# A change to a kernel

A Trainium2 kernel in Tile. Each change is traced through the code before it is run; then its result is given, and at the end why.

## The reference

~~~python
import jax, jax.numpy as jnp
from jax import lax
import numpy as np
D_MODEL = 1024
BATCH = 1
SEQ = 1024
DEPTH = 1
CHUNK = 64
POOL_GROUPS = 4
POOL_WINDOWS = (2, 4, 8, 16)
POOL_WIDTH = D_MODEL // 2
POOL_GROUP_DIM = POOL_WIDTH // POOL_GROUPS
SB_HEAD_DIM = 64
SB_HEADS = D_MODEL // 128
SB_WIDTH = SB_HEADS * SB_HEAD_DIM
SB_BLOCK = 128
MEM_LEN = 256
X_HEADS = 4
X_HEAD_DIM = D_MODEL // 16
X_WIDTH = X_HEADS * X_HEAD_DIM
N_BRANCHES = 3
D_FF = -(-8 * D_MODEL // (3 * 256)) * 256
RMS_EPS = 1e-6
IN_WIDTH = POOL_WIDTH + 3 * SB_WIDTH + X_WIDTH + N_BRANCHES * D_MODEL
kernel_name = "hybrid_pool_stickbreak_memx_block"
def rmsnorm(x, g):
    xf = x.astype(jnp.float32)
    y = xf * lax.rsqrt(jnp.mean(xf * xf, axis=-1, keepdims=True) + RMS_EPS) * g.astype(jnp.float32)
    return y.astype(x.dtype)
def pool_mixer(p, w_mix, scale):
    b, s, _ = p.shape
    pg = p.astype(jnp.float32).reshape(b, s, POOL_GROUPS, POOL_GROUP_DIM)
    c = jnp.concatenate([jnp.zeros((b, 1, POOL_GROUPS, POOL_GROUP_DIM), jnp.float32),
                         jnp.cumsum(pg, axis=1)], axis=1)
    windows = jnp.array(POOL_WINDOWS, jnp.int32)
    t1 = jnp.arange(1, s + 1, dtype=jnp.int32)[:, None]
    lo = jnp.maximum(t1 - windows[None, :], 0)
    g_idx = jnp.arange(POOL_GROUPS, dtype=jnp.int32)[None, :]
    c_lo = c[:, lo, g_idx]
    count = jnp.minimum(t1, windows[None, :]).astype(jnp.float32)
    mixed = (c[:, 1:] - c_lo) / count[None, :, :, None] - pg
    mixed = mixed.astype(p.dtype)
    y = jnp.einsum('bsgc,gcd->bsgd', mixed, w_mix)
    return y.reshape(b, s, POOL_WIDTH) * scale
def stick_breaking_attention(q, k, v):
    b, s, h, dh = q.shape
    nb = s // SB_BLOCK
    scale = 1.0 / float(np.sqrt(dh))
    kf = k.astype(jnp.float32).transpose(0, 2, 1, 3)
    vf = v.astype(jnp.float32).transpose(0, 2, 1, 3)
    qb = q.astype(jnp.float32).transpose(0, 2, 1, 3).reshape(b, h, nb, SB_BLOCK, dh)
    qb = qb.transpose(2, 0, 1, 3, 4)
    key_pos = jnp.arange(s, dtype=jnp.int32)[None, :]
    def one_block(args):
        q_blk, bi = args
        z = jnp.einsum('bhqd,bhkd->bhqk', q_blk, kf) * scale
        qpos = bi * SB_BLOCK + jnp.arange(SB_BLOCK, dtype=jnp.int32)[:, None]
        mask = key_pos < qpos
        log1m = jnp.where(mask, jax.nn.log_sigmoid(-z), 0.0)
        excl = lax.cumsum(log1m, axis=3, reverse=True) - log1m
        a = jnp.where(mask, jnp.exp(jax.nn.log_sigmoid(z) + excl), 0.0)
        return jnp.einsum('bhqk,bhkd->bhqd', a, vf)
    out = lax.map(one_block, (qb, jnp.arange(nb, dtype=jnp.int32)))
    out = out.transpose(1, 0, 3, 2, 4).reshape(b, s, h * dh)
    return out.astype(q.dtype)
def memory_cross_attention(q, mem_n, w_mem_kv):
    b, s = q.shape[:2]
    m = mem_n.shape[1]
    kv = (mem_n @ w_mem_kv).reshape(b, m, 2, X_HEADS, X_HEAD_DIM)
    mk, mv = kv[:, :, 0], kv[:, :, 1]
    scores = jnp.einsum('bshd,bmhd->bhsm', q.astype(jnp.float32), mk.astype(jnp.float32))
    p = jax.nn.softmax(scores / float(np.sqrt(X_HEAD_DIM)), axis=-1)
    out = jnp.einsum('bhsm,bmhd->bshd', p, mv.astype(jnp.float32))
    return out.reshape(b, s, X_WIDTH).astype(q.dtype)
def setup_inputs(seed: int = 0) -> dict:
    key = jax.random.key(seed)
    ks = jax.random.split(key, 20)
    f32 = jnp.float32
    def nrm(k, shape, fan_in):
        return jax.random.normal(k, shape, f32) * (fan_in ** -0.5)
    def gain(k, shape):
        return 1.0 + 0.02 * jax.random.normal(k, shape, f32)
    L = DEPTH
    return {
        "x": jax.random.normal(ks[0], (BATCH, SEQ, D_MODEL), f32),
        "mem": jax.random.normal(ks[1], (BATCH, MEM_LEN, D_MODEL), f32),
        "norm_mix_pre": gain(ks[2], (L, D_MODEL)),
        "w_in": nrm(ks[3], (L, D_MODEL, IN_WIDTH), D_MODEL),
        "w_pool_mix": nrm(ks[4], (L, POOL_GROUPS, POOL_GROUP_DIM, POOL_GROUP_DIM), POOL_GROUP_DIM),
        "pool_scale": gain(ks[5], (L, POOL_WIDTH)),
        "w_pool_o": nrm(ks[6], (L, POOL_WIDTH, D_MODEL), POOL_WIDTH),
        "w_sb_o": nrm(ks[7], (L, SB_WIDTH, D_MODEL), SB_WIDTH),
        "norm_mem": gain(ks[8], (L, D_MODEL)),
        "w_mem_kv": nrm(ks[9], (L, D_MODEL, 2 * X_WIDTH), D_MODEL),
        "w_x_o": nrm(ks[10], (L, X_WIDTH, D_MODEL), X_WIDTH),
        "w_out": nrm(ks[11], (L, D_MODEL, D_MODEL), D_MODEL),
        "norm_mix_post": gain(ks[12], (L, D_MODEL)),
        "norm_ffn_pre": gain(ks[13], (L, D_MODEL)),
        "w_ffn_in": nrm(ks[14], (L, D_MODEL, 2 * D_FF), D_MODEL),
        "w_ffn_out": nrm(ks[15], (L, D_FF, D_MODEL), D_FF),
        "norm_ffn_post": gain(ks[16], (L, D_MODEL)),
    }
def reference(x, mem, norm_mix_pre, w_in, w_pool_mix, pool_scale, w_pool_o, w_sb_o,
              norm_mem, w_mem_kv, w_x_o, w_out, norm_mix_post, norm_ffn_pre,
              w_ffn_in, w_ffn_out, norm_ffn_post):
    b, s, d = x.shape
    h = x
    for l in range(DEPTH):
        n = rmsnorm(h, norm_mix_pre[l])
        proj = n @ w_in[l]
        o0 = POOL_WIDTH
        o1 = o0 + 3 * SB_WIDTH
        o2 = o1 + X_WIDTH
        p_in = proj[..., :o0]
        qkv = proj[..., o0:o1].reshape(b, s, 3, SB_HEADS, SB_HEAD_DIM)
        xq = proj[..., o1:o2].reshape(b, s, X_HEADS, X_HEAD_DIM)
        gates = jax.nn.sigmoid(proj[..., o2:].astype(jnp.float32)).reshape(b, s, N_BRANCHES, d)
        y_pool = pool_mixer(p_in, w_pool_mix[l], pool_scale[l]) @ w_pool_o[l]
        y_sb = stick_breaking_attention(qkv[:, :, 0], qkv[:, :, 1], qkv[:, :, 2]) @ w_sb_o[l]
        mem_n = rmsnorm(mem, norm_mem[l])
        y_x = memory_cross_attention(xq, mem_n, w_mem_kv[l]) @ w_x_o[l]
        merged = (gates[:, :, 0] * y_pool.astype(jnp.float32)
                  + gates[:, :, 1] * y_sb.astype(jnp.float32)
                  + gates[:, :, 2] * y_x.astype(jnp.float32)).astype(h.dtype)
        h = h + rmsnorm(merged @ w_out[l], norm_mix_post[l])
        n2 = rmsnorm(h, norm_ffn_pre[l])
        gu = n2 @ w_ffn_in[l]
        ff = (jax.nn.silu(gu[..., :D_FF]) * gu[..., D_FF:]) @ w_ffn_out[l]
        h = h + rmsnorm(ff, norm_ffn_post[l])
    return h
_drawn_inputs = setup_inputs
def setup_inputs(seed=0):
    import zlib
    import numpy as np
    out = dict(_drawn_inputs(seed))
    spreads = {}
    factors = {'norm_mix_pre': 2.971,
     'pool_scale': 11.564,
     'norm_mem': 8.0,
     'norm_mix_post': 3.515,
     'norm_ffn_pre': 3.311,
     'norm_ffn_post': 17.547}
    for name, (base, spread) in spreads.items():
        noise = np.random.default_rng([zlib.crc32(name.encode()), seed]).standard_normal(out[name].shape)
        drawn = base * np.exp(spread * noise) if base else spread * noise
        out[name] = __import__('jax').numpy.asarray(drawn.astype(out[name].dtype))
    for name, factor in factors.items():
        out[name] = (out[name] * factor).astype(out[name].dtype)
    return out
~~~

## The kernel

This version passes the check below. Parts that the changes do not touch are left out, as marked.

~~~python
from contextlib import ExitStack
import concourse.bass as bass
import concourse.tile as tile
from concourse import mybir
from concourse.masks import make_identity
from concourse._compat import with_exitstack
F32 = mybir.dt.float32
F32R = mybir.dt.float32r
AF = mybir.ActivationFunctionType
ALU = mybir.AluOpType
PSUM = bass.MemoryType.PSUM
P = 128
D = 1024
KT = D // P
S = 1024
C = 512
NC = S // C
MEM = 256
NH = 8
HD = 64
XH = 4
DFF = 2816
NFF = DFF // P
EPS = 1e-6
SCALE = 0.125
LEAD = 8
HOLD = 3
EARLY = 3
PAIRED = 6
FILL_FIRST = 4
FILL_LAST = 8
TB = C // P
G_PRE, G_MEM, G_FPRE, G_POOL = 0, 8, 16, 24
@with_exitstack
def hybrid_block(
    ctx: ExitStack,
    tc: tile.TileContext,
    x: bass.AP,
    x_rows: bass.AP,
    mem: bass.AP,
    gains: bass.AP,
    post: bass.AP,
    w_pool: bass.AP,
    w_pool_l: bass.AP,
    w_q: bass.AP,
    w_k: bass.AP,
    w_v: bass.AP,
    w_xq: bass.AP,
    w_gate: bass.AP,
    w_mix: bass.AP,
    w_pool_o: bass.AP,
    w_sb_o: bass.AP,
    w_mk: bass.AP,
    w_mv: bass.AP,
    w_x_o: bass.AP,
    w_out: bass.AP,
    w_ffn_in: bass.AP,
    w_ffn_out: bass.AP,
    out: bass.AP,
):
    nc = tc.nc
    const = ctx.enter_context(tc.tile_pool(name="const", bufs=1))
    act = ctx.enter_context(tc.tile_pool(name="act", bufs=32))
    wpool = ctx.enter_context(tc.tile_pool(name="w", bufs=6))
    ap_ = ctx.enter_context(tc.tile_pool(name="a", bufs=16))
    b1p = ctx.enter_context(tc.tile_pool(name="b1", bufs=8))
    b2p = ctx.enter_context(tc.tile_pool(name="b2", bufs=8))
    cp = ctx.enter_context(tc.tile_pool(name="c", bufs=12))
    dp = ctx.enter_context(tc.tile_pool(name="d", bufs=6))
    rp = ctx.enter_context(tc.tile_pool(name="r", bufs=4))
    small = ctx.enter_context(tc.tile_pool(name="small", bufs=3))
    dram = ctx.enter_context(tc.tile_pool(name="dram", bufs=1, space=bass.MemoryType.DRAM))
    pa = ctx.enter_context(tc.tile_pool(name="pa", bufs=3, space=PSUM))
    pz = ctx.enter_context(tc.tile_pool(name="pz", bufs=2, space=PSUM))
    pt = ctx.enter_context(tc.tile_pool(name="pt", bufs=2, space=PSUM))
    pv = ctx.enter_context(tc.tile_pool(name="pv", bufs=1, space=PSUM))
    def t_act():
        return act.tile([P, C], F32R, tag="act", name="act")
    def t_a(dt=F32):
        return ap_.tile([P, C], dt, tag="a", name="a")
    def t_b1(dt=F32):
        return b1p.tile([P, C], dt, tag="b1", name="b1")
    def t_b2(dt=F32):
        return b2p.tile([P, C], dt, tag="b2", name="b2")
    def t_c(dt=F32):
        return cp.tile([P, C + 16], dt, tag="c", name="c")
    def t_d(dt=F32):
        return dp.tile([P, C + 16], dt, tag="d", name="d")
    def t_g():
        return small.tile([P, C], F32, tag="g", name="g", bufs=2)
    def t_r(dt=F32):
        return rp.tile([P, C + 16], dt, tag="r", name="r")
    def load(dst, src, queue=nc.sync):
        if dst.dtype == F32R and queue is not nc.gpsimd:
            dst, src = dst.bitcast(F32), src.bitcast(F32)
        tc.keep_in_program_order(queue.dma_start(dst, src))
    def ps_a():
        return pa.tile([P, C], F32, tag="pa", name="pa")
    def ps_z():
        return pz.tile([P, C], F32, tag="pz", name="pz")
    def ps_t():
        return pt.tile([P, C], F32, tag="pt", name="pt")
    def ps_v():
        return pv.tile([P, C], F32, tag="pv", name="pv")
    g_sb = const.tile([P, 28], F32, name="g_sb")
    nc.gpsimd.dma_start(g_sb, gains)
    ident = const.tile([P, P], F32, name="ident")
    make_identity(nc, ident)
    ones = const.tile([P, P], F32, name="ones")
    nc.vector.memset(ones, 1.0)
    mhalf = const.tile([P, 4], F32, name="mhalf")
    nc.vector.memset(mhalf, -0.5)
    zero = const.tile([P, 1], F32, name="zero")
    nc.vector.memset(zero, 0.0)
    warm = const.tile([P, 1], F32, name="warm")
# ... lines 116 to 119 left out
    rcnt = const.tile([P, 16], F32, name="rcnt")
    for k in range(16):
        nc.gpsimd.memset(rcnt[:, k : k + 1], 1.0 / (16 - k))
    def gain(base, k):
        return g_sb[:, base + k : base + k + 1]
    def split(src, n=C, lo=nc.vector, into=None):
        ws = wpool.tile([P, C], F32, tag="ws", name="ws", bufs=3)
        load(ws[:, :n], src)
        if into is None:
            wh = wpool.tile([P, C], F32R, tag="wh", name="wh", bufs=5)
            wl = wpool.tile([P, C], F32R, tag="wl", name="wl", bufs=5)
        else:
            wh, wl = into(), into()
        with tc.high_priority():
            nc.scalar.copy(wh[:, :n], ws[:, :n])
            lo.tensor_sub(wl[:, :n], ws[:, :n], wh[:, :n].bitcast(F32))
        return wh, wl
    def mm3(ps, lh, ll, rh, rl, first, last, onto=False):
        nc.tensor.matmul(ps, lh, rh, start=first, stop=False, skip_group_check=onto)
        nc.tensor.matmul(ps, lh, rl, start=False, stop=False, skip_group_check=onto)
        nc.tensor.matmul(ps, ll, rh, start=False, stop=last, skip_group_check=onto)
    def split_ps(hi, lo, ps):
        nc.scalar.copy(hi, ps)
        nc.vector.tensor_sub(lo, ps, hi.bitcast(F32))
    def inv_root(v, n):
        r = small.tile([P, 4], F32, tag="rc", name="rc")
        nc.gpsimd.tensor_tensor(r[:, :n], v[:, :n], mhalf[:, :n], ALU.pow)
        return r
    def rms_rows(ssum, width, pc, dst):
# ... lines 149 to 153 left out
        v = small.tile([P, 4], F32, tag="rv", name="rv")
        nc.vector.tensor_scalar(v[:, :nb], pc[:, :nb], 1.0 / D, EPS, ALU.mult, ALU.add)
        r = inv_root(v, nb)
        diag = t_r()
        for b in range(nb):
            nc.vector.tensor_scalar(
# ... lines 160 to 166 left out
    xgl = [[None] * NC for _ in range(KT)]
    ssum = [t_r()[:, :C] for _ in range(NC)]
    pp = [[ps_a(), ps_a()], [ps_a(), ps_z()], [ps_z(), ps_v()], [None, None]]
    w_units = [None] * KT
    def pool_step(k):
        wh, wl = w_units[k]
        for g in range(3):
            for c in range(NC):
                gs = slice(g * P, (g + 1) * P)
                mm3(pp[g][c], wh[:, gs], wl[:, gs], xgh[k][c], xgl[k][c], k == 0, k == KT - 1)
    xs = []
    for k in range(KT):
        for c in range(NC):
            if c == 0:
                xr = act.tile([P, C], F32, tag="act", name="act")
                xs.append(xr)
            else:
                xr = t_d()[:, :C]
            load(xr, x[k, c])
            if c == 0:
                w_units[k] = split(w_pool[k], 3 * P)
            nc.scalar.activation(xgh[k][c], xr, AF.Copy, scale=gain(G_PRE, k))
            xgl[k][c] = (t_b1 if k < 4 else t_b2)(F32R)
            nc.vector.scalar_tensor_tensor(
                xgl[k][c], xr, gain(G_PRE, k), xgh[k][c].bitcast(F32), ALU.mult, ALU.subtract
# ... lines 192 to 200 left out
    HK = KT // 2
    A = {n: [None] * HK for n in ("11", "12", "21", "22", "S1", "S2", "S3", "S4")}
    def parts(src, hi, lo, eng=nc.vector):
        nc.scalar.copy(hi, src)
        eng.tensor_sub(lo, src, hi.bitcast(F32))
        return hi, lo
    def normed_x(k, c, t, kept=False):
        if not kept:
            load(t, x[k, c])
        nc.vector.scalar_tensor_tensor(t, t, gain(G_PRE, k), rbc[c], ALU.mult, ALU.mult)
        return t
# ... lines 212 to 216 left out
    for q in range(4):
        h, l = t_act(), t_act()
        for i in range(2):
            k, s = 2 * q + i, slice(i * MEM, (i + 1) * MEM)
# ... lines 221 to 230 left out
    for c in range(NC):
        rb = t_r()[:, :C]
        rms_rows(ssum[c], C, pc[:, c * TB : (c + 1) * TB], rb)
        rbc.append(rb)
        pool_step(4 + c)
        if c == 1:
            first_mk = [split(w_mk[0, half]) for half in range(2)]
            first_gate = [t_g(), t_g()]
            for half in range(2):
                load(first_gate[half], w_gate[KT, half])
        else:
            for q in range(HK):
                A["11"][q] = parts(normed_x(q, 0, xs[q], True), t_act(), t_act())
    for q in range(4):
        sq = t_c()[:, :C]
# ... lines 246 to 253 left out
    for q in range(HK):
        A["12"][q] = parts(normed_x(q + HK, 0, xs[q + HK], True), t_act(), t_act())
    raw_d = [
        [dram.tile([P, C], F32, name=f"raw{g}{c}") for c in range(NC)] for g in range(4)
    ]
    pp[3] = [ps_a(), ps_a()]
    def keep_raw(g, c):
        t = t_c()[:, :C]
        nc.scalar.copy(t, pp[g][c])
        nc.gpsimd.dma_start(raw_d[g][c], t)
# ... lines 264 to 273 left out
    def project(src, m, cs=range(NC), lo=nc.vector, ps=ps_a):
        accs = {c: ps() for c in cs}
        for half in range(2):
            wh, wl = split(src[m, half], lo=lo)
            for c in cs:
                for q in range(4):
                    k, qs = half * 4 + q, slice(q * P, (q + 1) * P)
                    ah, al = A[("1", "2")[c] + ("1", "2")[half]][q]
                    mm3(accs[c], wh[:, qs], wl[:, qs], ah, al, k == 0, k == KT - 1)
        return accs
    def stack_k(ps, n, hi, lo):
        nc.scalar.copy(hi[0][:HD, :n], ps[:HD, :n])
        nc.scalar.copy(hi[1][HD:, :n], ps[HD:, :n])
        nc.vector.tensor_sub(lo[0][:HD, :n], ps[:HD, :n], hi[0][:HD, :n].bitcast(F32))
        nc.vector.tensor_sub(lo[1][HD:, :n], ps[HD:, :n], hi[1][HD:, :n].bitcast(F32))
        for t in (hi, lo):
            nc.gpsimd.dma_start(t[0][HD:, :n], t[0][:HD, :n])
            nc.gpsimd.dma_start(t[1][:HD, :n], t[1][HD:, :n])
    def split_v(ps, n_heads, dst, scale=None):
        v = dst.rearrange("p (a b d) -> p a b d", b=4, d=HD)[:, : n_heads // 2]
        pv_ = ps[:, : n_heads * HD].rearrange("p (a b d) -> p a b d", b=2, d=HD)
        if scale is None:
            nc.scalar.copy(v[:, :, 0:4:3, :], pv_)
            nc.vector.tensor_sub(v[:, :, 1:3, :], pv_, v[:, :, 0:4:3, :].bitcast(F32))
# ... lines 298 to 304 left out
    def add_halves(ps, n, e, dst):
        own, other = (slice(0, HD), slice(HD, P)) if e == 0 else (slice(HD, P), slice(0, HD))
        t = small.tile([P, MEM], F32, tag="t", name="t", bufs=2)
        nc.scalar.copy(t[own, :n], ps[other, :n])
        nc.vector.tensor_add(dst[own], ps[own, :n], t[own, :n])
    mkh = [t_c(F32R)[:, :C] for _ in range(2)]
    mkl = [t_c(F32R)[:, :C] for _ in range(2)]
    for p in range(2):
# ... lines 313 to 320 left out
        mk = small.tile([P, MEM], F32, tag="t", name="t", bufs=2)
        nc.vector.tensor_mul(mk, pk[:, :MEM], rmb[:, :MEM])
        stack_k(mk, MEM, hi, lo)
    mv = [t_c(F32R)[:, :C] for _ in range(2)]
    pmv = [ps_a(), ps_a()]
    for q in range(4):
        wh, wl = split(w_mv[q])
        for i in range(2):
            k, s = 2 * q + i, slice(i * MEM, (i + 1) * MEM)
            for b in range(2):
                bs = slice(b * P, (b + 1) * P)
                mm3(
                    pmv[b][:, :MEM], mnh[k][:, bs], mnl[k][:, bs], wh[:, s], wl[:, s],
                    k == 0, k == KT - 1,
                )
    for b in range(2):
        split_v(pmv[b], XH, mv[b], rm[:, b : b + 1])
    def w_parts(u, lo=nc.vector):
        wh = wpool.tile([P, C], F32R, tag="wh", name="wh", bufs=5)
        wl = wpool.tile([P, C], F32R, tag="wl", name="wl", bufs=5)
        return parts(u, wh, wl, lo)
    def product(ps, w, a, first=False):
        wh, wl = w
        for q in range(HK):
            qs = slice(q * P, (q + 1) * P)
            ah, al = A[a][q]
            mm3(ps, wh[:, qs], wl[:, qs], ah, al, first and q == 0, q == HK - 1, not first)
    def copied(ps):
        t = t_c()[:, :C]
        nc.scalar.copy(t, ps)
        return t
    def aside():
        if background:
            background.pop(0)()
    background = []
    def quarters(src, m):
        raw = [[None, None], [None, None]]
        for h, i in ((0, 0), (1, 0), (0, 1), (1, 1)):
            raw[h][i] = t_b2()
            load(raw[h][i], src[m + i, h])
        return raw
    def opening(raw, sink, other=ps_a):
        (b11, b12), (b21, b22) = raw
        X, Y = ps_a(), other()
        product(X, w_parts(b11), "11", True)
        p1 = copied(X)
        product(Y, w_parts(b21), "12", True)
        nc.vector.tensor_add(p1, Y, p1)
        sink(0, 0, p1)
        return X
    def pairs(jobs, raws=None):
        raws = raws or [jobs[0][0]()]
        ahead = len(raws)
        opened = [opening(raws[j], jobs[j][1], (ps_a, ps_z)[j]) for j in range(ahead)]
        for j, (_, sink) in enumerate(jobs):
            (b11, b12), (b21, b22) = raws[j]
            if len(raws) == j + 1 < len(jobs):
                raws.append(jobs[j + 1][0]())
            X, Y = opened[j], ps_a()
            t = b11
            nc.vector.tensor_sub(t, b12, t)
            product(Y, w_parts(t), "S1", True)
            s5 = copied(Y)
            aside()
            nc.vector.tensor_sub(t, b22, t)
            product(X, w_parts(t), "S2")
            s2 = copied(X)
            product(Y, w_parts(b22), "S4")
            nc.vector.tensor_add(s2, Y, s2)
            sink(0, 1, s2)
            aside()
            nc.vector.tensor_sub(b12, b22, b12)
            product(X, w_parts(b12), "S3")
            nc.vector.tensor_add(s5, X, s5)
            sink(1, 1, s5)
            nc.vector.tensor_sub(b21, b21, t)
            if len(opened) == j + 1 < len(jobs):
                opened.append(opening(raws[j + 1], jobs[j + 1][1]))
            product(X, w_parts(b21), "22")
            sink(1, 0, X)
            aside()
    gated = [
        [[dram.tile([P, C], F32, name=f"gt{b}{m}{c}") for c in range(NC)] for m in range(KT)]
        for b in range(3)
    ]
    def to_gate(b, m):
        def sink(c, i, t):
            u = t_g() if c == 1 and i == 0 else t
            nc.scalar.activation(u, t, AF.Sigmoid)
            nc.gpsimd.dma_start(gated[b][m + i][c], u)
        return sink
    gate_accs = {}
    def gate_step(t, half, c, w):
        wh, wl = w
        if half == 0:
            gate_accs[t, c] = ps_a()
        for q in range(HK):
            qs = slice(q * P, (q + 1) * P)
            ah, al = A[("1", "2")[c] + ("1", "2")[half]][q]
            mm3(
                gate_accs[t, c], wh[:, qs], wl[:, qs], ah, al,
                half == 0 and q == 0, half == 1 and q == HK - 1,
            )
        if half == 1:
            gt = t_g()
            nc.scalar.activation(gt, gate_accs.pop((t, c)), AF.Sigmoid)
            nc.gpsimd.dma_start(gated[t // KT][t % KT][c], gt)
    def early(m):
        for half in range(2):
            w = w_parts(first_gate[half]) if m == 0 else split(w_gate[KT + m, half])
            gate_step(KT + m, half, 0, w)
    early(0)
    sums, a22 = [None] * HK, [None] * HK
    for q in range(HK):
        room = t_d if q < 3 else t_r
        sums[q], a22[q] = normed_x(q, 1, room()[:, :C]), normed_x(q + HK, 1, room()[:, :C])
        nc.vector.tensor_add(sums[q], sums[q], a22[q])
        A["S1"][q] = parts(sums[q], t_act(), t_act())
    xq_raws = [quarters(w_xq, 0)]
    early(1)
    xq_raws.append(quarters(w_q, 0))
    early(2)
    for q in range(HK):
        nc.vector.tensor_sub(sums[q], sums[q], xs[q])
        A["S2"][q] = parts(sums[q], t_a(F32R), t_a(F32R))
    for q in range(HK):
        u = xs[q + HK]
        nc.vector.tensor_sub(u, u, sums[q])
        A["S4"][q] = parts(u, t_a(F32R), t_a(F32R))
    for q in range(HK):
        nc.vector.tensor_sub(sums[q], a22[q], sums[q])
        A["S3"][q] = parts(sums[q], t_b1(F32R), t_b1(F32R))
    for q in range(HK):
        A["22"][q] = parts(a22[q], t_act(), t_act())
    def part_tiles(name, n):
        return [
            [[dram.tile([P, C], F32R, name=f"{name}{p}{c}{i}") for i in range(2)] for c in range(NC)]
            for p in range(n)
        ]
    xq_d, q_d, k_d = part_tiles("xq", 2), part_tiles("q", 4), part_tiles("k", 4)
    def to_parts(dst, m):
        def sink(c, i, t):
            hi, lo = parts(t, t_d(F32R)[:, :C], t_d(F32R)[:, :C])
            for u, d in zip((hi, lo), dst[m + i][c]):
                nc.gpsimd.dma_start(d, u)
        return sink
    def stacked(dst, src, e):
        r = slice(e * HD, (e + 1) * HD)
        load(dst[:HD], src[e][r])
        load(dst[HD:], src[1 - e][r])
    def twice(dst, src, e):
        for half in (slice(0, HD), slice(HD, P)):
            load(dst[half], src[e * HD : (e + 1) * HD])
    xo_d = [
        [[dram.tile([P, C], F32R, name=f"xo{p}{c}{i}") for i in range(2)] for c in range(NC)]
        for p in range(2)
    ]
    def scores(h, t2):
        if t2 == 0:
            xq[h] = [t_r(F32R)[:, :C] for _ in range(NC)]
            for c in range(NC):
                stacked(xq[h][c], xq_d[h // 2][c], h % 2)
        ms = slice(h % 2 * MEM, (h % 2 + 1) * MEM)
        z, ew = ps_z(), t_c()[:, :C]
        st = small.tile([P, 8], F32, tag="st", name="st")
        for i in range(2):
            b, zs = 2 * (t2 % 2) + i, slice(i * MEM, (i + 1) * MEM)
            q = xq[h][t2 // 2][:, b * P : (b + 1) * P]
            nc.tensor.matmul(z[:, zs], q, mkh[h // 2][:, ms], start=True, stop=False)
            nc.tensor.matmul(z[:, zs], q, mkl[h // 2][:, ms], start=False, stop=True)
            nc.vector.reduce_max(st[:, i : i + 1], z[:, zs], axis=mybir.AxisListType.X)
# ... lines 492 to 503 left out
    def recalled(h, ew, dst):
        ptr = ps_t()
        for i in range(2):
            for b in range(2):
# ... lines 508 to 511 left out
                )
        ah, al = t_d(F32R)[:, :C], t_d(F32R)[:, :C]
        split_ps(ah, al, ptr)
        po = ps_v()
# ... lines 516 to 525 left out
    def recall(n):
        def step():
            h, t2 = units[n]
            if n == 0:
                ready[0] = scores(*units[0])
            if n % 8 == 0:
                xo[:] = [t_g() for _ in range(NC)]
            if n + 1 < len(units):
                ready[n + 1] = scores(*units[n + 1])
            recalled(h, ready.pop(n), xo[t2 // 2][:, (t2 % 2) * MEM : (t2 % 2 + 1) * MEM])
            if n % 8 == 7:
                for c in range(NC):
                    oh, ol = parts(xo[c], t_d(F32R)[:, :C], t_d(F32R)[:, :C])
                    nc.gpsimd.dma_start(xo_d[h // 2][c][0], oh)
                    nc.gpsimd.dma_start(xo_d[h // 2][c][1], ol)
        return step
    ph = [[None] * NC for _ in range(4)]
    pl = [[None] * NC for _ in range(4)]
    ph_d = part_tiles("ph", 4)
    def pooled(g, c):
        def step():
            win = 2 << g
            p_in = t_c()
            load(p_in[:, :C], raw_d[g][c])
            if c == 1:
                nc.vector.memset(p_in[:, C:], 0.0)
            else:
                load(p_in[:, C:], raw_d[g][1][:, :16])
                nc.vector.tensor_mul(p_in[:, C:], p_in[:, C:], rbc[1][:, :16])
            nc.vector.tensor_mul(p_in[:, :C], p_in[:, :C], rbc[c])
            s = p_in
            step_, width = 1, C + 16
            while step_ < win:
                width -= step_
                nxt = t_c()
                nc.vector.tensor_add(nxt[:, :width], s[:, :width], s[:, step_ : step_ + width])
                s = nxt
                step_ *= 2
            e = slice(C - win + 1, C)
            if c == 1:
                fix = small.tile([P, 16], F32, tag="fix", name="fix")
                nc.vector.tensor_mul(fix[:, : win - 1], s[:, e], rcnt[:, 17 - win :])
            mixed = s[:, :C]
            nc.vector.scalar_tensor_tensor(
                mixed, mixed, 1.0 / win, p_in[:, :C], ALU.mult, ALU.subtract
            )
            if c == 1:
                nc.vector.tensor_sub(mixed[:, e], fix[:, : win - 1], p_in[:, e])
            mh, ml = parts(mixed, t_d(F32R)[:, :C], t_d(F32R)[:, :C])
            pm = ps_v()
            gs = slice(g * P, (g + 1) * P)
            mm3(pm, mix_h[:, gs], mix_l[:, gs], mh, ml, True, True)
            hi, lo = t_d(F32R)[:, :C], t_d(F32R)[:, :C]
            nc.scalar.activation(hi, pm, AF.Copy, scale=gain(G_POOL, g))
            nc.vector.scalar_tensor_tensor(
                lo, pm, gain(G_POOL, g), hi.bitcast(F32), ALU.mult, ALU.subtract
            )
            for t, d in zip((hi, lo), ph_d[g][c]):
                nc.gpsimd.dma_start(d, t)
        return step
    heads = {}
    def fetch(p, c):
        if c == 0:
            heads[p] = [[[None] * NC for _ in range(2)] for _ in range(3)]
        qst, kh, kl = heads[p]
        for e in range(2):
            for tiles in (qst, kh, kl):
                tiles[e][c] = t_c(F32R)[:, :C]
            stacked(qst[e][c], q_d[p][c], e)
            twice(kl[e][c], k_d[p][c][1], e)
            twice(kh[e][c], k_d[p][c][0], e)
        if p % 2 == 0 and c == 1:
            for j in range(KT - 1, -1, -1):
                v = v_sb[j][p // 2] = t_a(F32R)
                load(v, v_d[j][p // 2])
    mix_h, mix_l = split(w_mix)
    v_sb = [[None, None] for _ in range(KT)]
    v_d = [
        [dram.tile([P, C], F32R, name=f"v{j}{h}") for h in range(2)] for j in range(KT)
    ]
    def second_q():
        background.extend(recall(n) for n in range(len(units)))
        background.extend(pooled(g, c) for g in range(4) for c in (1, 0))
        background.append(lambda: fetch(0, 0))
        return quarters(w_q, 2)
    pairs(
        [
            (None, to_parts(xq_d, 0)),
            (None, to_parts(q_d, 0)),
            (second_q, to_parts(q_d, 2)),
        ],
        xq_raws,
    )
    pairs([(lambda m=m: quarters(w_k, m), to_parts(k_d, m)) for m in (0, 2)])
    W = C // 2
    raw = [[[None, None], [None, None]], [[None, None], [None, None]]]
    for h, i in ((0, 0), (1, 0), (0, 1), (1, 1)):
        for j in range(2):
            raw[h][i][j] = t_b2()
            for q in range(2):
                load(
# ... lines 627 to 629 left out
    def v_product(banks, ws, a, first=False):
        for b in range(TB):
            ps = banks[b // 2][:, (b % 2) * W : (b % 2 + 1) * W]
            bs = slice(b * P, (b + 1) * P)
            for k in range(HK):
                ah, al = A[a][k]
                wh, wl = ws[k // 2]
                qs = slice((k % 2) * W, (k % 2 + 1) * W)
                mm3(
                    ps, ah[:, bs], al[:, bs], wh[:, qs], wl[:, qs],
                    first and k == 0 and b % 2 == 0, k == HK - 1, not first or b % 2 == 1,
                )
    def two(us):
        return [w_parts(u) for u in us]
    def to_values(c, i, ts):
        for b in range(TB):
            t = t_d(F32R)[:, :C]
            split_v(ts[b // 2][:, (b % 2) * W : (b % 2 + 1) * W], 4, t)
            nc.gpsimd.dma_start(v_d[c * TB + b][i], t)
    def sub2(dst, x_, y_):
        for j in range(2):
            nc.vector.tensor_sub(dst[j], x_[j], y_[j])
    (b11, b12), (b21, b22) = raw
    X, Y = [ps_a(), ps_a()], [ps_a(), ps_z()]
    v_product(Y, two(b21), "12", True)
    p2 = [copied(t) for t in Y]
    aside()
    v_product(X, two(b11), "11", True)
    for i in range(2):
        nc.vector.tensor_add(p2[i], X[i], p2[i])
    to_values(0, 0, p2)
    aside()
    sub2(b11, b12, b11)
    v_product(Y, two(b11), "S1", True)
    s5 = [copied(t) for t in Y]
    aside()
    sub2(b11, b22, b11)
    v_product(X, two(b11), "S2")
    s2 = [copied(t) for t in X]
    aside()
    v_product(Y, two(b22), "S4")
    for i in range(2):
        nc.vector.tensor_add(s2[i], Y[i], s2[i])
    to_values(0, 1, s2)
    aside()
    sub2(b12, b22, b12)
    v_product(X, two(b12), "S3")
    for i in range(2):
        nc.vector.tensor_add(s5[i], X[i], s5[i])
    to_values(1, 1, s5)
    aside()
    sub2(b21, b21, b11)
    v_product(X, two(b21), "22")
    to_values(1, 0, X)
    pairs([(lambda m=m: quarters(w_gate, m), to_gate(0, m)) for m in range(0, PAIRED, 2)])
    while background:
        aside()
    for q in range(HK):
        u = normed_x(q, 1, t_d()[:, :C])
        A["21"][q] = parts(u, t_act(), t_act())
    later = [
        (b * KT + m, half, c)
        for b in range(3)
        for m in range(PAIRED if b == 0 else 0, KT)
        for half in range(2)
        for c in range(1 if b == 1 and m < EARLY else 0, NC)
    ]
    gate_units = list(dict.fromkeys((t, half) for t, half, _ in later))
    gate_w = {}
    def gate_load():
        if gate_units:
            t, half = gate_units.pop(0)
            ws = wpool.tile([P, C], F32, tag="ws", name="ws", bufs=3)
            load(ws, w_gate[t, half])
            gate_w[t, half] = ws
    def fill(n):
        for _ in range(n):
            t, half, c = later.pop(0)
            if gate_w[t, half].__class__ is not tuple:
                gate_w[t, half] = w_parts(gate_w[t, half])
                gate_load()
            gate_step(t, half, c, gate_w[t, half])
    for _ in range(3):
        gate_load()
    def sticks(qst, kh, kl, t2, e):
        att = {}
        carry = {}
        for c in range(t2 // 2, NC):
            rows = {}
            for i in (2 * t2, 2 * t2 + 1):
                qb = qst[e][i // 4][:, (i % 4) * P : (i % 4 + 1) * P]
                lo = (i % 4) * P if c == i // 4 else 0
                z = ps_z()
                nc.tensor.matmul(z[:, lo:], qb, kl[e][c][:, lo:], start=True, stop=False)
                nc.tensor.matmul(z[:, lo:], qb, kh[e][c][:, lo:], start=False, stop=True)
                sg, rest = t_b2(), t_a()
                nc.scalar.activation(rest[:, lo:], z[:, lo:], AF.Sigmoid, scale=-SCALE)
                nc.scalar.activation(sg[:, lo:], z[:, lo:], AF.Sigmoid, scale=SCALE)
                if c == i // 4:
                    for t, at, fill in ((rest, lo, 1.0), (sg, lo, 0.0)):
                        nc.gpsimd.affine_select(
                            t[:, at : at + P], t[:, at : at + P], [[1, P]], ALU.is_gt, fill,
                            base=0, channel_multiplier=-1,
                        )
                rows[i] = lo, sg, rest
            for i, (lo, sg, rest) in rows.items():
                ex = t_r()
                start = 1.0 if c == i // 4 else carry[i][:, C : C + 1]
                if c == i // 4:
                    nc.gpsimd.memset(ex[:, lo : lo + 1], 1.0)
                else:
                    nc.gpsimd.tensor_copy(ex[:, lo : lo + 1], start)
                nc.vector.tensor_tensor_scan(
                    ex[:, lo + 1 : C + 1], rest[:, lo:], zero.broadcast_to([P, C - lo]), start,
                    ALU.mult, ALU.add,
                )
# ... lines 746 to 750 left out
    def values(t2, e, h, att, dst):
        po = ps_v()
        for j2 in range(t2, 4):
# ... lines 754 to 756 left out
            for j in (2 * j2 + 1, 2 * j2):
                rows = [i for i in (2 * t2, 2 * t2 + 1) if j >= i]
                for n, i in enumerate(rows):
# ... lines 760 to 763 left out
                    )
                blocks.append((j, col, len(rows) * P))
                col += len(rows) * P
            ah, al = t_d(F32R), t_d(F32R)
            split_ps(ah[:, :col], al[:, :col], ptr[:, :col])
            for n, (j, at, wd) in enumerate(blocks):
                vs = v_sb[j][h // 4][:, (h % 4) * P : (h % 4 + 1) * P]
                last = j2 == 3 and n == 1
                nc.tensor.matmul(
                    po[:, :wd], vs, al[:, at : at + wd], start=j2 == t2 and n == 0, stop=False
                )
                nc.tensor.matmul(po[:, :wd], vs, ah[:, at : at + wd], start=False, stop=last)
        add_halves(po, MEM, e, dst)
    fill(FILL_FIRST)
    inside = len(later) - FILL_LAST
    done = filled = 0
    share = [15, 11, 7, 3]
# ... lines 781 to 783 left out
    def stick_unit(p, t2, e):
        if (t2, e) == (0, 0):
            fetch(p, 1)
        if (t2, e) == (2, 0) and p < 3:
            fetch(p + 1, 0)
        return sticks(*heads[p], t2, e)
    ahead = stick_unit(*units[0])
    for n, (p, t2, e) in enumerate(units):
        att = ahead
        if n + 1 < len(units):
            ahead = stick_unit(*units[n + 1])
        if e == 0 and t2 == 0:
            for c in range(NC):
                o_sb[p][c] = t_b1()
# ... lines 798 to 803 left out
    def w_merge(m):
        x_unit = split(w_x_o[m // 2], lo=nc.gpsimd) if m % 2 == 0 else merge_w[-1][0]
        merge_w.append(
            (x_unit, split(w_sb_o[m], lo=nc.gpsimd), split(w_pool_o[m], lo=nc.gpsimd))
        )
    merge_w = []
    fill(len(later))
    for c in range(NC):
        for g in range(4):
# ... lines 813 to 819 left out
    for c in range(NC):
        for p in range(4):
            oh[p][c] = t_c(F32R)[:, :C]
            ol[p][c] = t_c(F32R)[:, :C] if c == 0 else t_b2(F32R)
            nc.scalar.copy(oh[p][c], o_sb[p][c])
            nc.vector.tensor_sub(ol[p][c], o_sb[p][c], oh[p][c].bitcast(F32))
# ... lines 826 to 834 left out
    for m in range(KT):
        if m + 1 < KT:
            w_merge(m + 1)
        else:
            early = [split(w_out[0, k], lo=nc.gpsimd) for k in range(2)]
        (xwh, xwl), (wh, wl), (pwh, pwl) = merge_w[m]
        for c in range(NC):
# ... lines 842 to 850 left out
            for q in range(2):
                qs = slice(q * 256 + (m % 2) * P, q * 256 + (m % 2 + 1) * P)
                xh, xl = xo[2 * c + q]
                mm3(px, xwh[:, qs], xwl[:, qs], xh, xl, q == 0, q == 1)
            gt = [t_d()[:, :C] for _ in range(3)]
            for b in range(3):
                load(gt[b], gated[b][m][c])
# ... lines 858 to 861 left out
            nc.vector.tensor_add(gt[1], gt[1], gt[2])
            mgh[m][c], mgl[m][c] = t_act(), t_act()
            nc.scalar.copy(mgh[m][c], gt[1])
            nc.vector.tensor_sub(mgl[m][c], gt[1], mgh[m][c].bitcast(F32))
    def mean_squares(st, v, n):
        nc.gpsimd.tensor_tensor(v[:, :n], st[:, :n], st[:, n : 2 * n], ALU.add)
        nc.gpsimd.tensor_scalar(v[:, :n], v[:, :n], EPS, None, ALU.add)
    hid_d = [[dram.tile([P, C], F32, name=f"hid{t}{h}") for h in range(2)] for t in range(KT)]
# ... lines 870 to 872 left out
    for c in range(NC):
        st = small.tile([P, 8], F32, tag="st1", name="st1")
        for h in range(2):
            ps = [ps_a(), ps_a(), ps_a(), ps_v()] if h == 0 else [ps_z(), ps_z(), ps_t(), ps_t()]
            for k in range(KT):
                wh, wl = early[k] if c == h == 0 and k < 2 else split(w_out[h, k], lo=nc.gpsimd)
                if c == 0 and k == 4:
                    g_post[0][h] = t_r()[:, :C]
                    load(g_post[0][h], post[0:1, h * C : (h + 1) * C].broadcast_to([P, C]))
                for b in range(TB):
                    bs = slice(b * P, (b + 1) * P)
                    mm3(ps[b], mgh[k][c][:, bs], mgl[k][c][:, bs], wh, wl, k == 0, k == KT - 1)
            for b in range(TB):
                t = hid[c * TB + b][h] = t_a()
                nc.vector.tensor_mul(t, ps[b], g_post[0][h])
                sq = t_d()[:, :C]
                nc.scalar.activation(
                    sq, ps[b], AF.Square, scale=1.0 / 32, accum_out=st[:, h * TB + b : h * TB + b + 1]
                )
        v = small.tile([P, 4], F32, tag="rv", name="rv")
        mean_squares(st, v, TB)
        r = inv_root(v, TB)
        st = small.tile([P, 8], F32, tag="st1", name="st1")
        for b in range(TB):
            for h in range(2):
# ... lines 898 to 900 left out
                nc.vector.scalar_tensor_tensor(t, t, r[:, b : b + 1], xr, ALU.mult, ALU.add)
                sq = t_d()[:, :C]
                nc.scalar.activation(
                    sq, t, AF.Square, scale=1.0 / 32, accum_out=st[:, h * TB + b : h * TB + b + 1]
                )
                nc.gpsimd.dma_start(hid_d[c * TB + b][h], t)
        v = small.tile([P, 4], F32, tag="rv", name="rv")
# ... lines 908 to 910 left out
        for b in range(TB):
            for h in range(2):
                hn[b][h] = t_b2()
                nc.vector.tensor_scalar(
                    hn[b][h], hid[c * TB + b][h], r[:, b : b + 1], None, ALU.mult
                )
        def normed(k, tile_):
            pn = ps_z() if c == 0 else ps_t() if k // HK == 0 else ps_v()
            for b in range(TB):
                nc.tensor.transpose(
                    pn[:, b * P : (b + 1) * P], hn[b][k // 4][:, (k % 4) * P : (k % 4 + 1) * P], ident
                )
            raw = tile_()[:, :C]
            nc.scalar.activation(raw, pn, AF.Copy, scale=gain(G_FPRE, k))
            return raw
        if c == 0:
            for k in range(KT):
                raw1[k] = normed(k, t_b1 if k < HK else t_c)
                A["11" if k < HK else "12"][k % HK] = parts(raw1[k], t_act(), t_act())
    def b_half(j, half, up=0, tile_=t_b2):
        u = tile_()
        load(u, w_ffn_in[2 * j + up, half])
        return u
    def opening(j, hold=True, lo=nc.vector):
        X = ps_a() if hold else ps_z()
        Z = ps_z() if j < LEAD else ps_t()
        product(X, split(w_ffn_in[2 * j, 0], lo=lo), "11", True)
        p1 = copied(X)
        product(Z, split(w_ffn_in[2 * j, 1], lo=lo), "12", True)
        g1 = p1 if hold else t_c()[:, :C]
        nc.vector.tensor_add(g1, Z, p1)
        nc.scalar.activation(g1, g1, AF.Silu)
        if hold:
            return X, g1
        d = [dram.tile([P, C], F32, name=f"open{j}_{i}") for i in range(2)]
        nc.gpsimd.dma_start(d[0], p1)
        nc.gpsimd.dma_start(d[1], g1)
        return None, d
# ... lines 949 to 951 left out
    with tc.high_priority():
        for q in range(HK):
            s[q], a22[q] = normed(q, t_a), normed(q + HK, t_d)
            nc.vector.tensor_add(s[q], s[q], a22[q])
            A["S1"][q] = parts(s[q], t_act(), t_act())
        for q in range(HK):
            nc.vector.tensor_sub(s[q], s[q], raw1[q])
            A["S2"][q] = parts(s[q], t_act(), t_act())
        for q in range(HK):
            u = raw1[q + HK]
            nc.vector.tensor_sub(u, u, s[q])
            A["S4"][q] = parts(u, t_a(F32R), t_a(F32R))
        for q in range(HK):
            nc.vector.tensor_sub(s[q], a22[q], s[q])
            A["S3"][q] = parts(s[q], t_b1(F32R), t_b1(F32R))
        for q in range(HK):
            A["22"][q] = parts(a22[q], t_a(F32R), t_a(F32R))
    HF = NFF // 2
    ff_d = {
        n: [dram.tile([P, C], F32, name=f"ff{n}_{k}") for k in range(HF)]
        for n in ("11", "12", "21", "22", "S1", "S2", "S3", "S4")
    }
    def keep(n, k, t):
        nc.gpsimd.dma_start(ff_d[n][k], t)
    def halves(j):
        return [[b_half(j, i, u) for u in range(2)] for i in range(2)]
    def added(ps, t):
        u = t_c()[:, :C]
        nc.vector.tensor_add(u, ps, t)
        return u
    raw = halves(0)
    for j in range(NFF):
        (b11, b12), (b21, b22) = raw
        X, g1 = opened[j]
        if X is None:
            d = g1
            p1, g1 = t_c()[:, :C], t_c()[:, :C]
            load(p1, d[0])
            load(g1, d[1])
        held = X is not None
        if not held:
            X = ps_a()
# ... lines 994 to 1000 left out
        Y = ps_z()
        t = wpool.tile([P, C], F32, tag="ws", name="ws", bufs=3)
# ... lines 1003 to 1005 left out
        nc.vector.tensor_sub(t, b22, t)
        product(X, w_parts(t), "S2", not held)
        s2 = copied(X) if held else added(X, p1)
        product(Y, w_parts(b22), "S4")
# ... lines 1010 to 1015 left out
        nc.vector.tensor_sub(b21, b21, t)
        if j + 1 < NFF and j + 1 >= LEAD:
            opened.append(opening(j + 1))
        product(X, w_parts(b21), "22")
        g2 = t_d()[:, :C]
        if held:
            nc.scalar.activation(g2, X, AF.Silu)
# ... lines 1023 to 1030 left out
        else:
            keep("12", k, f1)
            keep("22", k, f2)
            u3 = t_d()[:, :C]
            nc.vector.tensor_sub(u3, u1, u2)
            keep("S3", k, u3)
# ... lines 1037 to 1039 left out
            keep("S2", k, u1)
            u4 = t_d()[:, :C]
            nc.vector.tensor_sub(u4, f1, u1)
            keep("S4", k, u4)
    X = [ps_a(), ps_a(), ps_a(), ps_v()]
    Y = [ps_z(), ps_z(), ps_t(), ps_t()]
    slots = [t_a] * 12 + [lambda: act.tile([P, C], F32, tag="act", name="act")] * 32
    wu = {}
    def w_raw(i, h, k):
        if (i, h, k) not in wu:
            u = slots.pop()()
            load(u, w_ffn_out[i * HF + k, h])
            wu[i, h, k] = u
        return wu[i, h, k]
    T = [None] * HF
# ... lines 1055 to 1075 left out
    def a_of(n, k):
        u = t_b2()
        load(u, ff_d[n][k])
        return parts(u, t_d(F32R)[:, :C], t_d(F32R)[:, :C])
    def out_product(banks, a, b, first=False):
        for k in range(HF):
            ah, al = a_of(a, k)
            wh, wl = w_parts(b_of(b, k))
            for i in range(TB):
                bs = slice(i * P, (i + 1) * P)
                mm3(banks[i], ah[:, bs], al[:, bs], wh, wl, first and k == 0, k == HF - 1, not first)
    def add_bank(t, ps):
        nc.vector.tensor_add(t, ps, t)
# ... lines 1089 to 1103 left out
    for h in range(2):
        g_post[1][h] = t_r()[:, :C]
        load(g_post[1][h], post[1:2, h * C : (h + 1) * C].broadcast_to([P, C]))
    def residual(t):
        res = [t_b2(), t_b2()]
        for h in range(2):
            load(res[h], hid_d[t][h])
        return res
    def finish(t, first_ps, res):
        st = small.tile([P, 8], F32, tag="st1", name="st1")
        for h in (1, 0):
            src = first_ps if h == 0 and first_ps is not None else y[t][h]
            sq = t_d()[:, :C]
            nc.scalar.activation(sq, src, AF.Square, scale=1.0 / 32, accum_out=st[:, h : h + 1])
            if src is not y[t][h]:
                y[t][h] = t_c()[:, :C]
            nc.vector.tensor_mul(y[t][h], src, g_post[1][h])
        v = small.tile([P, 4], F32, tag="rv", name="rv")
# ... lines 1122 to 1131 left out
    for k in range(HF):
        u = t_b2()
        load(u, ff_d["22"][k])
        room = [t_act() if k < 8 else t_a(F32R) for _ in range(4)]
        last.append((parts(u, *room[:2]), parts(b_of("T4", k), *room[2:])))
        if k < TB:
            finish(k, None, residual(k))
# ... lines 1139 to 1148 left out
_INS = [
    "x", "x_rows", "mem", "gains", "post", "w_pool", "w_pool_l", "w_q", "w_k", "w_v", "w_xq", "w_gate", "w_mix", "w_pool_o",
    "w_sb_o", "w_mk", "w_mv", "w_x_o", "w_out", "w_ffn_in", "w_ffn_out",
]
def kernel(**inputs):
# ... lines 1154 to 1157 left out
    def columns(w):
        return w.reshape(2, 4, P, -1, P).transpose(3, 0, 2, 1, 4).reshape(-1, 2, P, C)
    def rows(w, per):
        return w.reshape(-1, P, w.shape[1] // (P * per), P * per).transpose(2, 1, 0, 3).reshape(w.shape[1] // (P * per), P, -1)
    def vec(g):
        return g.reshape(-1, P).T
# ... lines 1164 to 1169 left out
    arrays = {
# ... lines 1171 to 1186 left out
        "w_xq": columns(w_in[:, o1:o2]),
        "w_gate": columns(w_in[:, o2:]),
        "w_mix": a["w_pool_mix"][0].transpose(1, 0, 2).reshape(P, C),
        "w_pool_o": rows(a["w_pool_o"][0], 1),
# ... lines 1191 to 1200 left out
    for name in _INS:
        v = np.ascontiguousarray(arrays[name])
        feeds[f"in_{name}_dram"] = v
        args.append(
            nc.dram_tensor(
# ... lines 1206 to 1208 left out
    args.append(nc.dram_tensor("out_0_dram", (KT, P, D), F32, kind="ExternalOutput").ap())
# ... lines 1210 to 1215 left out
~~~

## The check

Each version is built for the chip and then run in the instruction-level simulator with its race detector on. The run must end, and the outputs must be finite and agree with the reference within bounds. A version can fail by a data race, a semaphore race, a deadlock, NaN or inf, wrong values, a read of memory that it has not written, or a refusal by the build. The simulator fills memory that was never written with NaN and refuses most reads of bytes that still belong to an earlier tile. Tile gives a tile its slot at its first write; tiles of one tag take their slots in the order in which the code first writes them, while other ready work may be reordered; a deadlock over slots is found when the kernel is built. The race detector takes semaphore waits and drains, with what follows from them, as order. Queue order serves between TensorE's matmuls and transposes, except in the row-tile case below; on another engine it does not order a compute instruction's write after an earlier compute instruction's read, whatever the distance. It also counts as data races, when nothing orders them, two engines on one PSUM bank and 32-partition quadrant, reads included; two matmuls from different row tiles of one tiling mode into one bank and quadrant; and two Pool instructions in which different Q7 cores both read or both write the same 16 partitions, the cores being counted from each operand's start partition. A wait on an engine's compute instruction covers its earlier compute instructions. Most reads of SBUF or PSUM bytes last written under another tensor's name are refused, padding included.

## Change 1, to the kernel above

~~~diff
--- before.py
+++ after.py
@@ -25,8 +25,8 @@
 SCALE = 0.125
 LEAD = 8
 HOLD = 3
-EARLY = 3
-PAIRED = 6
+EARLY = 4
+PAIRED = 8
 FILL_FIRST = 4
 FILL_LAST = 8
 TB = C // P
@@ -368,14 +368,16 @@
         nc.vector.tensor_add(p1, Y, p1)
         sink(0, 0, p1)
         return X
-    def pairs(jobs, raws=None):
+    def pairs(jobs, raws=None, beside_last=None):
         raws = raws or [jobs[0][0]()]
         ahead = len(raws)
         opened = [opening(raws[j], jobs[j][1], (ps_a, ps_z)[j]) for j in range(ahead)]
         for j, (_, sink) in enumerate(jobs):
             (b11, b12), (b21, b22) = raws[j]
-            if len(raws) == j + 1 < len(jobs):
+            if len(raws) == j + 1 and j + 1 < len(jobs):
                 raws.append(jobs[j + 1][0]())
+            elif beside_last is not None:
+                beside_last()
             X, Y = opened[j], ps_a()
             t = b11
             nc.vector.tensor_sub(t, b12, t)
@@ -571,7 +573,7 @@
             )
             if c == 1:
                 nc.vector.tensor_sub(mixed[:, e], fix[:, : win - 1], p_in[:, e])
-            mh, ml = parts(mixed, t_d(F32R)[:, :C], t_d(F32R)[:, :C])
+            mh, ml = parts(mixed, t_r(F32R)[:, :C], t_r(F32R)[:, :C])
             pm = ps_v()
             gs = slice(g * P, (g + 1) * P)
             mm3(pm, mix_h[:, gs], mix_l[:, gs], mh, ml, True, True)
@@ -681,12 +683,15 @@
     sub2(b21, b21, b11)
     v_product(X, two(b21), "22")
     to_values(1, 0, X)
-    pairs([(lambda m=m: quarters(w_gate, m), to_gate(0, m)) for m in range(0, PAIRED, 2)])
+    a21 = []
+    pairs(
+        [(lambda m=m: quarters(w_gate, m), to_gate(0, m)) for m in range(0, PAIRED, 2)],
+        beside_last=lambda: a21.extend(normed_x(q, 1, t_b2()) for q in range(HK)),
+    )
+    for q in range(HK):
+        A["21"][q] = parts(a21[q], t_act(), t_act())
     while background:
         aside()
-    for q in range(HK):
-        u = normed_x(q, 1, t_d()[:, :C])
-        A["21"][q] = parts(u, t_act(), t_act())
     later = [
         (b * KT + m, half, c)
         for b in range(3)
@@ -694,6 +699,7 @@
         for half in range(2)
         for c in range(1 if b == 1 and m < EARLY else 0, NC)
     ]
+    later[:2 * NC] = sorted(later[: 2 * NC], key=lambda n: (n[2], n[1]))
     gate_units = list(dict.fromkeys((t, half) for t, half, _ in later))
     gate_w = {}
     def gate_load():
~~~

### Trace

1. The hunks in order.
 - `EARLY` goes from 3 to 4 and `PAIRED` from 6 to 8. Both shape `later`, and `PAIRED` also sets the number of gate pair jobs.
 - `pairs` gains `beside_last`, called at a job that fetches no further quarters.
 - `pooled` moves `mh, ml` from tag d (6 slots) to tag r (4 slots).
 - The gate `pairs` call loads `a21` into four b2 tiles beside its last job. The `A["21"]` parts now come before the `while background` drain.
 - `later[:4]` is sorted by (c, half), which changes `gate_units` and the `pa` accumulators open together.

2. `PAIRED` = 8. The jobs are m = 0, 2, 4, 6. Each job's sink is called at (0,0), (0,1), (1,1), (1,0) and writes `gated[0][m + i][c]`. Over four jobs that is m 0..7 with both c, so 16 tiles. `later` with b = 0 has `range(8, 8)`, which is empty. Branch 0 is covered exactly once.

3. `EARLY` = 4. Which gate tiles of branch 1 does `later` still produce? The line is `for c in range(1 if b == 1 and m < EARLY else 0, NC)`. For b = 1 and m = 0, 1, 2, 3 only c = 1 remains; for m = 4..7 both c remain. So c = 0 of m = 0..3 has to come from `early(m)`, which calls `gate_step(KT + m, half, 0, w)`.

4. Who calls `early`? The printed calls are `early(0)` before the sums, then `early(1)` after `xq_raws = [quarters(w_xq, 0)]`, and `early(2)` after `xq_raws.append(quarters(w_q, 0))`. The diff adds no `early(3)`. With the old constant 3 the three calls matched m < 3 exactly, so a hidden fourth call would have computed a unit twice before. The stretch around these calls is printed in full, and later the name is rebound by `early = [split(w_out[0, k], ...)]`. Hence (t = 11, half, c = 0) is in neither list.

5. Does anything else write `gated[1][3][0]`? The writers are `to_gate(b, m)`, used only as `to_gate(0, m)`, and `gate_step`, fed by `early` and `fill`. `gated[t // KT][t % KT][c]` with t = 11 and c = 0 is reached by neither. The tile `gt130` is a DRAM tile under its own name, so no other tensor's store fills it.

6. Is it read? The merge loop runs m = 0..7 and c = 0, 1 with `for b in range(3): load(gt[b], gated[b][m][c])`. At m = 3, c = 0, b = 1 this loads `gated[1][3][0]`. First trip m = 0, c = 0: `early(0)` wrote it. m = 2, c = 0: `early(2)` wrote it. m = 3, c = 0: no writer. m = 4, c = 0: `fill` writes it from (12, 0, 0) and (12, 1, 0). Last trip m = 7, c = 1: `fill`. One 128 x 512 fp32 tile is therefore loaded unwritten, and `gt[1]` enters the merged sum.

7. The count of `later`. Before: 8 + (3·2 + 5·4) + 32 = 66. After: 0 + (4·2 + 4·4) + 32 = 56. `inside` is 56 − 8 = 48 minus the four already popped by `fill(FILL_FIRST)`, so 44. `fill(len(later))` drains the remainder. The pacing lines near `share` are left out, but they only spend this list and do not add units to it.

8. The sort. The first four entries are (8,0,1), (8,1,1), (9,0,1), (9,1,1); sorted by (c, half) they become (8,0,1), (9,0,1), (8,1,1), (9,1,1). `gate_units` starts (8,0), (9,0), (8,1), (9,1). Three `gate_load` calls fill the three ws slots. Each `fill` trip converts one and then loads the next, so (9,1) goes into the slot of (8,0) after its parts. Accumulators (8,1) and (9,1) are both open: two of three `pa` banks, each starting with its own `start` at half 0, q 0 and closed by `FILL_FIRST` = 4. Separate banks keep the accumulate bits apart; the Trainium skill's PSUM page says that two groups open at once in the same bank and quadrant cannot both use `first_mm`.

9. `beside_last`. With four jobs, j = 0, 1, 2 satisfy `len(raws) == j + 1 and j + 1 < len(jobs)`; j = 3 falls to the `elif`, one call. The b2 tag has 8 slots: raws[2] four, raws[3] four, then a21 four. raws[2] has its last reader, `w_parts(b21)`, in job 2, traced before the a21 loads. The slots free without needing anything later. In the other `pairs` calls `beside_last` is None.

10. Are `x` and `rbc[1]` valid for a21? `normed_x` loads `x[q, 1]`, an input, and multiplies by `rbc[1]`, a t_r tile. It must still be live, which leads to the r tag: rbc[0] and rbc[1] hold two, and `xq[h]` holds two until its last `scores`. Background order is 16 recalls, then 8 pooled, then fetch. The last `scores` is issued in the recall with n = 14, so the first `mh, ml` find the xq slots releasable: 2 + 2 = 4. Successive pooled steps reuse those two after `mm3`. The operands remain F32R [128, 512] in SBUF, legal for the matmul.

11. Background length. Asides before the gate jobs: 6 in the first `pairs`, 6 for w_k, 6 in the values block, making 18. The gate jobs add 12, against 25 steps. The list is empty inside the third job, so moving the parts before `while background` changes nothing. `A["21"]` takes eight act slots; S1's eight have their last reader in job 3, and `later` reads only 11, 12, 21 and 22.

12. Weighing. The sort, the b2 placement and the r placement close. The missing unit does not: `gated[1][3][0]` has a reader at merge m = 3, c = 0 and no writer on any schedule. Being a DRAM tile never stored, it should be met as a read of unwritten memory, at the load itself or when the build seeks a place for it; NaN in the output would be the consequence if the read were let through. The forecast is a failure by reading memory that was never written.

Verdict before the run: it reads memory that it has not written, or goes out of bounds (chance of passing: 3 in 100).

### Result

The version produced NaN or inf.

~~~text
NonfiniteError: gt130_917 has 65536 nan elements, 100%
~~~

## Trying a fix

Trace steps 4 to 6 found it: `EARLY = 4` removes (11, half, 0) from `later` without an `early(3)`. `gt130_917` is `gated[1][3][0]`; its 65536 NaN elements are 128 x 512. The repair calls `early(3)` beside `early(2)`, where parts 11 and 12 exist, keeping `EARLY = 4`.

~~~diff
--- before.py
+++ after.py
@@ -443,4 +443,5 @@
     xq_raws.append(quarters(w_q, 0))
     early(2)
+    early(3)
     for q in range(HK):
         nc.vector.tensor_sub(sums[q], sums[q], xs[q])
~~~

Both halves of gate unit 11 now accumulate for c = 0 and store `gated[1][3][0]` once, so every gate tile has a writer. The added unit takes one more pa bank in turn, two more ws/wh/wl rounds and one g slot; each is released by its own readers. No later work is needed to free them. A race that the NaN stop hid in the new r or b2 placement is the remaining risk, and it looks small. Chance of passing: 90 in 100.

The patched version passed the check.

The run confirms that storing `gated[1][3][0]` was all the check still needed; the patched version was not run on a chip. The patch cures the fault by computing the missing unit, and it gives up neither `EARLY = 4` nor any other hunk. The r and b2 placements and the sort passed only together, so no hunk is proven alone. The printed code shows no further gate tile without a writer.

## Why change 1 failed

The deciding rule is that each gate tile needs a writer before its load. It comes from the code: `range(1 if b == 1 and m < EARLY else 0, NC)` takes units out of `later`, and only the hand-written `early` calls put them back. The NaN fill comes from the check's description. Before the change the two agreed, `EARLY = 3` with three calls. A chip would be harmed too, by the code: the merge load would bring in whatever bytes HBM held as a gate (not run).

The trace in hindsight. The verdict was right, but the form was not fully met. Step 4 decided it, and step 5 then ruled out every other writer. Step 12 is false where it forecasts "a failure by reading memory that was never written": the check gave the failure as NaN or inf. It also errs in offering the build as a place where the fault may be met, since the build went through. It keeps NaN only as a consequence in the output, while the message names the gate tile itself. The message does not print which instruction was running, so it does not refute the step's other place, the load. The counts hold on recount: 66 and 56 units, 44 left inside, 18 asides before the gate jobs, 25 background steps. Step 10, and the 16 recalls in step 11, rest on the left-out definition of `units`. The pass of the patched version settles, for the check, the doubts about the r slots, the b2 slots and the sort; no second fault showed.

To carry over. When a constant moves units of work out of one list and separate hand-written calls must cover them, count those calls against the new value and name a writer for each DRAM tile that is later loaded.
